# A change to a kernel

A Trainium2 kernel in raw Bass for eight cores. Each change is traced through the code before it is run; then its result is given, and at the end why.

## The inputs

From the reference program:

~~~python
D_MODEL = 1024
BATCH = 1
SEQ = 1024
DEPTH = 1
EPS = 1e-6
CONV_DIM = 512
CONV_WIDTH = 31
NSA_HEADS = 8
NSA_KV_HEADS = 2
HEAD_DIM = 64
NSA_GROUP = NSA_HEADS // NSA_KV_HEADS
NSA_Q_DIM = NSA_HEADS * HEAD_DIM
NSA_KV_DIM = NSA_KV_HEADS * HEAD_DIM
CMP_LEN = 32
CMP_STRIDE = 16
CMP_HIDDEN = 128
SEL_BLOCK = 64
SEL_TOPK = 16
WINDOW = 512
Q_BLOCK = 128
FORCE_SCORE = 1e4
LRU_DIM = 512
LRU_HEADS = 8
LRU_BLOCK = LRU_DIM // LRU_HEADS
LRU_CONV_WIDTH = 4
LRU_C = 8.0
FFN_DIM = ((-(-8 * D_MODEL // 3)) + 255) // 256 * 256
IN_SIZES = [2 * CONV_DIM, NSA_Q_DIM, 6 * NSA_KV_DIM, 3 * NSA_HEADS, LRU_DIM, LRU_DIM]
IN_DIM = sum(IN_SIZES)
IN_SPLITS = [int(v) for v in np.cumsum(IN_SIZES)[:-1]]
N_BRANCH = 3
kernel_name = "hybrid_conv_nsa_rglru_adaln"
~~~

The reference program's inputs, by name, type and shape, before any split over the cores:

~~~text
x: float32 [1, 1024, 1024]
c: float32 [1, 1024]
w_mod: float32 [1, 1024, 6144]
b_mod: float32 [1, 6144]
norm_mix: float32 [1, 1024]
norm_ffn: float32 [1, 1024]
w_in: float32 [1, 1024, 3352]
conv_w_dw: float32 [1, 31, 512]
conv_b_dw: float32 [1, 512]
conv_ln_g: float32 [1, 512]
conv_ln_b: float32 [1, 512]
conv_w_out: float32 [1, 512, 1024]
nsa_pe_k: float32 [1, 32, 64]
nsa_w_ck1: float32 [1, 2048, 128]
nsa_w_ck2: float32 [1, 128, 64]
nsa_pe_v: float32 [1, 32, 64]
nsa_w_cv1: float32 [1, 2048, 128]
nsa_w_cv2: float32 [1, 128, 64]
nsa_w_out: float32 [1, 512, 1024]
lru_w_conv: float32 [1, 4, 512]
lru_b_conv: float32 [1, 512]
lru_w_a: float32 [1, 8, 64, 64]
lru_b_a: float32 [1, 512]
lru_w_x: float32 [1, 8, 64, 64]
lru_b_x: float32 [1, 512]
lru_lam: float32 [1, 512]
lru_w_out: float32 [1, 512, 1024]
w_merge: float32 [1, 1024, 3072]
b_merge: float32 [1, 3072]
w_out: float32 [1, 1024, 1024]
w_ffn_in: float32 [1, 1024, 5632]
w_ffn_out: float32 [1, 2816, 1024]
final_norm: float32 [1024]
~~~

## The kernel

This version passes the check below. Parts that the changes do not touch are left out, as marked.

~~~python
from contextlib import ExitStack
import numpy as np
import concourse.bass as bass
from concourse import mybir
F32 = mybir.dt.float32
F32R = mybir.dt.float32r
ALU = mybir.AluOpType
ACT = mybir.ActivationFunctionType
NCORES = 8
P = 128
S = 1024
D = 1024
KT = D // P
NB = S // P
OWN = S - P
HW = 512
EPS = 1e-6
CONV = 512
CC = CONV // P
TAPS = 31
HALO = TAPS - 1
NCV = P + HALO
LTAPS = 4
HD = 64
HEADS = 8
GROUP = 4
CMP_LEN, CMP_STRIDE = 32, 16
NL = CMP_LEN // 2
NCMP = (S - CMP_LEN) // CMP_STRIDE + 1
WIN = 512
KW = WIN + P
# ... lines 32 to 35 left out
SLOPES = [2.0 ** (-8.0 * (h + 1) / HEADS) for h in range(HEADS)]
KB = 1024
C_Q = 2 * CONV
C_KV = C_Q + HEADS * HD
C_GATE = C_KV + 6 * P
C_LX = C_GATE + 3 * HEADS
# ... lines 42 to 46 left out
for _name, _len in (("valid", NB), ("keep", NB), ("b_sc0", KT), ("b_sh0", KT), ("norm_mix", KT), ("b_sc2", KT),
                    ("b_sh2", KT), ("b_g1", KT), ("b_g2", KT), ("norm_ffn", KT), ("conv_b", CC), ("ln_g", CC), ("ln_b", CC), ("lru_b", CC),
                    ("lru_ba", CC), ("lru_bx", CC), ("lam", CC), ("conv_w", CC * TAPS), ("lru_w", CC * LTAPS),
                    ("pe_k", NL), ("pe_v", NL)):
    COL[_name] = (_n, _len)
    _n += _len
NCOL = _n
# ... lines 54 to 61 stand in the diff
UNITS += [f"wo{h}{k}" for h in range(2) for k in QK]
for _i in range(NF + 2):
    if _i < NF:
        UNITS += [f"fi{_i}{k}" for k in QK]
# ... lines 66 to 76 stand in the diff
    for u in units:
        if u == AT["fi00"]:
            more = list(range(n, n + extra))
            ring = more + ring if extra_first else ring + more
        i = ring.pop(0)
        ring.append(i)
        slot[u] = i
# ... lines 84 to 86 left out
        last[i] = u
    return slot, before, count
RAW_SLOT, RAW_BEFORE, RAW_COUNT = slots(range(len(UNITS)), NRL, NRLX, True)
HI_SLOT, HI_BEFORE, _ = slots(SPLIT, NHI, NHIX, False)
MOD_REST = (("sc2", 4), ("sh2", 3), ("g1", 2), ("g2", 5))
NMP = 3
def build(nc):
    def dram(name, shape, kind="ExternalInput"):
        return nc.dram_tensor(name, shape, F32, kind=kind).ap()
    x_d = dram("x", [S, D])
    cols_d = dram("cols", [P, NCOL])
    units_d = dram("units", [PE_USED[-1], P, UW])
    wgate_d = dram("w_gate", [P, KT * 3 * HEADS])
# ... lines 100 to 105 left out
    wax_d = dram("w_ax", [CC, P, 2 * P])
    out_d = dram("out", [P, D], "ExternalOutput")
    ctx = ExitStack()
    with ctx:
        def at(name, shape, dt, kb):
            return nc.alloc_sbuf_tensor_at(name, shape, dt, offset=16512 + int(kb * KB))
        def sem(name):
            return ctx.enter_context(nc.semaphore(name))
        PS = ctx.enter_context(nc.psum_tensor("PS", [P, 8, HW], F32))
        flat = PS[:].rearrange("p b n -> p (b n)")
        HH = at("HH", [P, KT, S], F32R, 0)
        HL = at("HL", [P, KT, S], F32R, 32)
        RAWU = at("RAWU", [P, NRL, UW], F32, 64)
        LOU = at("LOU", [P, NRL, UW], F32R, 64)
        HIU = at("HIU", [P, NHI, UW], F32R, 100)
        RAWX = at("RAWX", [P, NRLX, UW], F32, 176)
        LOX = at("LOX", [P, NRLX, UW], F32R, 176)
        HIX = at("HIX", [P, NHIX, UW], F32R, 128)
        HPL = at("HPL", [P, KT, S], F32, 32)
        X = at("X", [P, NB, D], F32, 0)
        JUNK = at("JUNK", [P, D], F32, 60)
        XT = at("XT", [P, KT, S], F32, 128)
# ... lines 128 to 130 left out
        LXT = at("LXT", [P, CC, S], F32, 128)
        XR = at("XR", [P, 2, S], F32, 144)
        RA = at("RA", [P, S], F32, 152)
        RI = at("RI", [P, S], F32, 156)
        VST = at("VST", [P, S], F32, 166.5)
        VWT = at("VWT", [P, KW], F32, 170.5)
        V = at("V", [P, NB + KW // P, P], F32, 173)
        ST = at("ST", [P, NL, NCMP], F32, 179.5)
        ST2 = at("ST2", [P, NL, 2 * NCMP + 1], F32, 183.5)
        BS = at("BS", [P, S], F32, 192)
        BW = at("BW", [P, KW], F32, 196)
        BC = at("BC", [P, 64], F32, 198.5)
        HID = at("HID", [P, 2, NCMP], F32, 198.75)
        SG = at("SG", [P, CC, NCV], F32, 166.5)
# ... lines 145 to 151 stand in the diff
        QTOK = at("QTOK", [P, HW], F32, 17.5)
        QS = at("QS", [P, GROUP, P], F32, 19.5)
        KALL = at("KALL", [P, S + KW], F32, 160)
        KH = at("KH", [P, S + KW], F32R, 153)
        KL = at("KL", [P, S + KW], F32R, 160)
        QH = at("QH", [P, GROUP, P], F32R, 166.5)
        QL = at("QL", [P, GROUP, P], F32R, 17.5)
# ... lines 159 to 161 left out
        LGTOK = at("LGTOK", [P, HW], F32, 38.5)
        LGG = at("LGG", [P, CC, P], F32, 40.5)
# ... lines 164 to 166 left out
        TMP = at("TMP", [P, HW], F32, 38.5)
        YN = at("YN", [P, CC, P], F32, 140)
        CSQ = at("CSQ", [P, CC, P], F32, 142)
# ... lines 170 to 185 left out
        CO = 203.25
# ... lines 187 to 189 left out
        KC = at("KC", [P, HD], F32, CO + 2.25)
        VC = at("VC", [P, P], F32, CO + 2.5)
        GT = at("GT", [P, 3 * HEADS], F32, CO + 3)
        W2 = at("W2", [P, 2, HD], F32, CO + 3.125)
        ONES = at("ONES", [P, P], F32, CO + 3.625)
        WG = at("WG", [P, KT, 3 * HEADS], F32, 169)
# ... lines 196 to 223 left out
        raw_loaded = [sem(f"raw_loaded{i}") for i in range(NRL + NRLX)]
# ... lines 225 to 235 left out
        def unit_used(name):
            return s["w_mm"], PE_USED[AT[name]]
        def slot_free(eng, name, before):
            u = AT[name]
            if u in before:
# ... lines 241 to 243 left out
                else:
                    eng.wait_ge(*unit_used(last))
            elif u >= AT["fi00"]:
                eng.wait_ge(*unit_used("out_nsa11"))
        def raw(name):
            i = RAW_SLOT[AT[name]]
            return RAWU[:, i, :] if i < NRL else RAWX[:, i - NRL, :]
# ... lines 251 to 256 left out
        def wait_raw(eng, name):
            eng.wait_ge(raw_loaded[RAW_SLOT[AT[name]]], 16 * RAW_COUNT[AT[name]])
        def make_hi(act, name):
            wait_raw(act, name)
            slot_free(act, name, HI_BEFORE)
            act.activation(high_half(name), raw(name), ACT.Copy).then_inc(s["w_hi"], 1)
# ... lines 263 to 305 left out
        SMALL_COL = {job: 3 * HW + P * (2 + i) for u in SMALL for i, job in enumerate(SMALL[u])}
# ... lines 307 to 313 left out
        def _(sp):
# ... lines 315 to 328 left out
            def load_unit(name):
                slot_free(sp, name, RAW_BEFORE)
                src = modr_d[int(name[3]), int(name[4])] if name.startswith("mod") else units_d[PE_USED[AT[name]] - 1]
                sp.dma_start(raw(name), src).then_inc(raw_loaded[RAW_SLOT[AT[name]]], 16)
# ... lines 333 to 336 left out
            def load_mod_row(v, r):
# ... lines 338 to 340 left out
                else:
                    sp.wait_ge(s["lru_done"], CC)
                sp.dma_start(MP[n % NMP][:], modr_d[v, r]).then_inc(mp_loaded[n % NMP], 16)
            def load_b_merge(n):
                if n:
                    sp.wait_ge(s["fill_used"], FILL_AT["gate", BRANCH[n - 1], 1] + 1)
                else:
                    sp.wait_ge(*unit_used("a3"))
                    sp.wait_ge(s["own_ready"], 1)
# ... lines 350 to 358 left out
                        load_mod0(b, (i,))
                load_unit(f"lx{b}")
            for b in range(2, 4):
                load_mod0(b)
                load_unit(f"lx{b}")
            sp.dma_start(W2[:].rearrange("p a b -> p (a b)"), w2_d).then_inc(s["w2_loaded"], 16)
            load_wax(0)
# ... lines 366 to 372 stand in the diff
            for k in QK:
                load_unit(f"q{k}")
            sp.wait_ge(*unit_used("a3"))
            sp.wait_ge(s["own_ready"], 1)
            load_b_merge(0)
            fill_units = UNITS[AT["gate_lru00"]:AT["out_nsa00"]]
            for name in fill_units[0:8]:
# ... lines 380 to 392 left out
            sp.dma_start(XO[:], x_t[NB - 1]).then_inc(s["xo_loaded"], 16)
            for u in range(AT["wo00"], len(UNITS)):
                load_unit(UNITS[u])
            sp.wait_ge(*unit_used("wo13"))
            sp.dma_start(FNB[:], fnorm_d.partition_broadcast(P)).then_inc(s["fn_loaded"], 16)
            for h in range(2):
                sp.wait_ge(s["fin_row"], h + 1)
                sp.dma_start(out_d[:, h * HW:(h + 1) * HW], OUTR[:, h * HW:(h + 1) * HW]).then_inc(s["out_stored"], 16)
            sp.wait_ge(s["out_stored"], 32)
        @block.gpsimd
        def _(pool):
# ... lines 404 to 417 left out
            for o, n, b in ((BS[:], [[1, S]], -OWN), (BW[:], [[1, KW]], -WIN), (BC[:, 0:NCMP], [[CMP_STRIDE, NCMP]], CMP_LEN - 1 - OWN)):
# ... lines 419 to 421 left out
            pool.affine_select(out=BW[:], in_=BW[:], compare_op=ALU.is_ge, fill=NEG, base=-1, pattern=[[1, KW]],
                               channel_multiplier=-1).then_inc(s["table_made"], 1)
        @block.scalar
        def _(act):
            hi = lambda name: make_hi(act, name)
# ... lines 427 to 434 left out
            def turned_x(i):
                if i < HALF:
                    act.wait_ge(s["xt_mm"], i + 1)
                    act.activation(XT[:, :, i * P:(i + 1) * P], x_banks(i), ACT.Copy).then_inc(s["xt_out_act"], 1)
                else:
                    act.wait_ge(s["xt_mm"], HALF + 2 * (i - HALF) + 2)
                    act.activation(XT[:, 4:8, i * P:(i + 1) * P], x_half_bank(i, 1), ACT.Copy).then_inc(s["xt_out_act"], 1)
            def h_high(b, half):
# ... lines 443 to 446 left out
                for k in (2 * b, 2 * b + 1):
                    act.activation(HH[:, k, ps], XT[:, k, ps], ACT.Identity, bias=GSH0[:, k:k + 1],
                                   scale=GSC0[:, k:k + 1]).then_inc(s["h_hi"], 1)
# ... lines 450 to 471 left out
            hi("lx1")
# ... lines 473 to 477 left out
            for b in (2, 3):
                hi(f"lx{b}")
                h_high(b, 0)
                h_high(b, 1)
            hi("kc")
            hi("vc")
            act.wait_ge(s["lam_abs"], 1)
            act.activation(SPT[2], SPT[1], ACT.Exp, scale=-1.0).then_inc(s["lam_exp"], 1)
            act.wait_ge(s["h_lo"], 2 * KT)
            for c in range(CC):
                if c < CC - 1:
                    act.wait_ge(s["lx_mm"], c + 1)
                else:
                    act.wait_ge(*unit_used("lx3"))
                act.activation(LXT[:, c, :].rearrange("p (h n) -> p h n", h=2), PS[:, c:8:4, :], ACT.Copy).then_inc(s["lx_out"], 1)
            def put(dst, bank, n, done, out):
                act.wait_ge(*done)
                act.activation(dst, flat[:, HW * bank:HW * bank + n], ACT.Copy).then_inc(s[out], 1)
            def put_window(dst, done, out):
                act.wait_ge(*done)
                act.activation(dst.rearrange("p (h n) -> p h n", h=2), PS[:, 4:6, 0:KW // 2], ACT.Copy).then_inc(s[out], 1)
            def lru_r(c):
                act.wait_ge(s["r_mm"], c + 1)
                if c == 0:
                    act.wait_ge(s["halved"], 1)
                if c:
                    act.wait_ge(s["lru_done"], c)
                act.activation(RA[:], PS[:, 6:8, :], ACT.Tanh, bias=col("lru_ba", c), scale=0.5).then_inc(s["r_out"], 1)
            def lru_i(c):
                act.wait_ge(s["i_mm"], c + 1)
                act.activation(RI[:], PS[:, 6:8, :], ACT.Tanh, bias=col("lru_bx", c), scale=0.5).then_inc(s["i_out"], 1)
                act.wait_ge(s["r_out"], c + 1)
                act.wait_ge(s["sp_ready"], 2)
                act.activation(LXT[:, c, :], RA[:], ACT.Tanh, bias=SP4[:, c:c + 1], scale=SP4[:, c:c + 1]).then_inc(s["lru_tanh"], 1)
                act.activation(RA[:], RA[:], ACT.Exp, bias=NSP4[:, c:c + 1], scale=NSP4[:, c:c + 1]).then_inc(s["lru_exp"], 1)
            def lru_root(c):
                act.wait_ge(s["lru_v"], c + 1)
                act.activation(LXT[:, c, :], LXT[:, c, :], ACT.Sqrt, scale=0.25).then_inc(s["lru_sqrt"], 1)
            def cross(a):
                act.wait_ge(s["st_ready"], 5 * a + 5)
                for g in range(2):
                    o = 1 - g
                    act.dma_start(ST2[o * HD:(o + 1) * HD, :, g * NCMP:(g + 1) * NCMP], ST[g * HD:(g + 1) * HD]).then_inc(s["st_crossed"], 16)
            def hidden(a):
                b = 2 * a
                act.wait_ge(*unit_used("w1" + "kv"[a] + "1"))
                act.activation(CB[:, a:a + 1], PS[:, b, 2 * NCMP:2 * NCMP + 1], ACT.Copy).then_inc(s["cb_ready"], 1)
                act.wait_ge(s["cb_ready"], a + 1)
                if a:
                    act.wait_ge(s["cout_mm"], 1)
                act.activation(HID[:], PS[:, b, 0:2 * NCMP].rearrange("p (g n) -> p g n", g=2), ACT.Gelu_apprx_tanh,
# ... lines 529 to 584 stand in the diff
            act.wait_ge(s["gate_mm"], 1)
            act.activation(GT[:], PS[:, 3, 0:3 * HEADS], ACT.Tanh, scale=0.5).then_inc(s["gate_out"], 1)
            act.wait_ge(s["qt_mm"], 1)
            act.wait_ge(s["const_set"], 11)
            for j in range(GROUP):
                act.activation(QS[:, j, :], PS[:, 1, j * P:(j + 1) * P], ACT.Copy, scale=QSC[:, j:j + 1]).then_inc(s["qs_ready"], 1)
            act.wait_ge(s["cv_ready"], 2)
            for heads in Q_PARTS:
                act.wait_ge(s["qs_ready"], heads.stop)
                js = slice(heads.start, heads.stop)
                act.activation(QH[:, js], QS[:, js], ACT.Copy).then_inc(s["att_hi"], 1)
            def exps(u):
# ... lines 597 to 599 left out
                for n, (a, e) in enumerate(((0, S), (S, S + KW), (S + KW, S + KW + NCMP))):
                    act.activation(PB[:, b, a:e], PB[:, b, a:e], ACT.Exp, bias=NM[b][:, n:n + 1], scale=slope,
                                   accum_out=DEN[b][:, n:n + 1]).then_inc(s["att_ex"], 1)
            def turned_p(u, k):
# ... lines 604 to 608 left out
                act.activation(PT[:, q % 2, 0:n, :].rearrange("p a b -> p (a b)"),
                               PS[:, 4 + TI[u, k] % 2, 0:n * P], ACT.Copy).then_inc(s["att_ev"], 1)
            def turned_o(u):
                act.wait_ge(s["att_tg"], OI[u] + 1)
                act.activation(YN[:, u // 2, :], PS[:, 4 + OI[u] % 2, 0:P], ACT.Copy).then_inc(s["att_ev"], 1)
            def merge_gate(n):
                act.wait_ge(s["fill_used"], FILL_AT["gate", BRANCH[n], 1] + 1)
                act.activation(GM[:, n, :], GM[:, n, :], ACT.Tanh, scale=0.5).then_inc(s["gm_ready"], 1)
            MERGE_GATE_AT = (2, 4, 7)
            exps(0)
            for u in range(NST):
                turned_p(u, 0)
                turned_p(u, 1)
                if u == 5:
                    act.wait_ge(s["small_used"], SMALL_AT["sum",] + 1)
                    act.wait_ge(s["merged_step"], 1)
                    act.activation(CSQ[:], CACC[:], ACT.Square).then_inc(s["ln_sq"], 1)
# ... lines 626 to 634 left out
                if u == 6:
                    act.wait_ge(s["ln_norm"], CC)
                    act.activation(CSQ[:], CACC[:], ACT.Tanh).then_inc(s["ln_tanh"], 1)
# ... lines 638 to 640 left out
            act.activation(G1B[:], PS[:, 2:4, :], ACT.Copy, scale=0.5).then_inc(s["g1_ready"], 1)
# ... lines 642 to 644 left out
            act.activation(G2B[:], PS[:, 0:2, :], ACT.Copy).then_inc(s["g2_ready"], 1)
            for h in range(2):
                act.wait_ge(s["mt_mm"], h + 1)
                act.activation(MT[:, 4 * h:4 * h + 4, :].rearrange("p a b -> p (a b)"), PS[:, 2 + h, :], ACT.Copy).then_inc(s["m_out"], 1)
# ... lines 649 to 657 left out
            for k in range(KT):
                if k % 4 == 0:
                    act.wait_ge(s["x2t_mm"], k // 4 + 1)
                act.activation(HT2[:, k, :], PS[:, 4 + k // 4, (k % 4) * P:(k % 4 + 1) * P], ACT.Identity,
                               bias=GSH2[:, k:k + 1], scale=GSC2[:, k:k + 1]).then_inc(s["h2_plain"], 1)
                if k % 2 == 1:
                    act.wait_ge(s["h2_plain"], k + 1)
                    act.activation(H2H[:, k - 1:k + 1, :], HT2[:, k - 1:k + 1, :], ACT.Copy).then_inc(s["h2_hi"], 1)
            for k in QK:
                hi(f"fi1{k}")
            def silu(i):
                act.wait_ge(*unit_used(f"fi{i}3"))
# ... lines 670 to 672 left out
            def f_high(i):
                act.wait_ge(s["ft_mm"], i + 1)
                if i >= 2:
                    act.wait_ge(*unit_used(f"fo{i - 2}1"))
                act.activation(FH[:, i % 2].rearrange("p a b -> p (a b)"), PS[:, 2 + i % 2, 0:FB], ACT.Copy).then_inc(s["f_hi"], 1)
# ... lines 678 to 694 left out
        def _(pe):
# ... lines 696 to 742 left out
            for k in range(KT):
                ins = lx_products(CC - 1, k, 1)
                if k % 2 == 1:
                    ins.then_inc(s["w_mm"], 1)
            def chan(unit, spans, done=None):
                wh, wl = halves(unit, KT)
                wait_unit(pe, unit)
                for out, a, n in spans:
                    i = 0
                    for w, h in ((wh, HH), (wl, HH), (wh, HL)):
                        for k in range(KT):
                            last = pe.matmul(out, w[:, k, :], h[:, k, a:a + n], start=(i == 0), stop=(i == 3 * KT - 1))
                            i += 1
                last.then_inc(s["w_mm"], 1)
            def full(bank):
                return [(PS[:, bank + h, :], h * HW, HW) for h in range(2)]
            def windowed(bank):
                n = KW // 2
                return [(PS[:, bank + h, 0:n], OWN - WIN + h * n, n) for h in range(2)]
            def lru_gate(a, c):
                if a == 0:
                    pe.wait_ge(wax_loaded[c % 2], 16 * (c // 2 + 1))
                    if c == 0:
                        pe.wait_ge(s["lx_out"], CC)
                    else:
                        pe.wait_ge(s["i_out"], c)
                    pe.wait_ge(s["xr_ready"], c + 1)
                else:
                    pe.wait_ge(s["r_out"], c + 1)
                for half in range(2):
                    last = pe.matmul(PS[:, 6 + half, :], WAX[:, c % 2, a, :], XR[:, c % 2, half * HW:(half + 1) * HW], start=True, stop=True)
                last.then_inc(s["i_mm" if a else "r_mm"], 1)
            def compress_in(a):
                names = [f"w1{'kv'[a]}{i}" for i in range(2)]
                w = [raw(name).rearrange("p (l n) -> p l n", l=NL // 2) for name in names]
# ... lines 778 to 781 left out
                for l in range(NL):
                    last = pe.matmul(PS[:, 2 * a, 0:2 * NCMP + 1], w[l // 8][:, l % 8, :], ST2[:, l, :],
                                     start=(l == 0), stop=(l == NL - 1))
                    if l % 8 == 7:
                        last.then_inc(s["w_mm"], 1)
            def compress_out(a):
                pe.wait_ge(s["hid_ready"], a + 1)
                if a == 0:
                    pe.wait_ge(s["w2_loaded"], 16)
                for g in range(2):
                    if a == 0:
                        last = pe.matmul(PS[g * HD:(g + 1) * HD, 1, P:P + NCMP], W2[:, 0, :], HID[:, g, :], start=True, stop=True)
# ... lines 794 to 799 stand in the diff
            chan("vc", full(2))
            lru_gate(1, 0)
            chan("ks", full(4))
            lru_gate(0, 1)
            pe.wait_ge(s["ks_out"], 1)
            chan("vs", full(4))
            lru_gate(1, 1)
            compress_in(0)
# ... lines 808 to 843 stand in the diff
                    for i, k in enumerate(ks):
                        terms += [(ha, wh, i, k, cols), (hb, wh, i, k, cols), (ha, wl, i, k, cols)]
                e = len(terms) if e is None else e
                last = None
                for n in range(a, e):
                    h, w, i, k, cols = terms[n]
                    last = pe.matmul(out, h[:, k, :], w[:, i, cols], start=(n == 0), stop=(n == len(terms) - 1))
                return last
            every = slice(0, HW)
            def by_two(out, name, ha, hb, n):
# ... lines 854 to 882 stand in the diff
            for j in range(GROUP):
                last = pe.transpose(PS[:, 1, j * P:(j + 1) * P], QTOK[:, j * P:(j + 1) * P], IDENT[:])
            last.then_inc(s["qt_mm"], 1)
            def scores(u):
                j, g = divmod(u, 2)
                r = slice(g * HD, (g + 1) * HD)
                q = QS[r, j, :]
# ... lines 890 to 895 left out
                for a in range(0, S + KW, HW):
                    cols = slice(a, min(a + HW, S + KW))
                    for n, (x, y) in enumerate(((qh, KH), (qh, KL), (ql, KH))):
                        pe.matmul(flat[:, cols], x, y[r, cols], start=(n == 0), stop=(n == 2))
                pe.matmul(PS[:, 3, P:P + NCMP], q, KC[r, 0:NCMP], start=True, stop=True).then_inc(s["att_sc"], 1)
            def turn_p(u, k):
# ... lines 902 to 904 left out
                for i, (br, kt, a) in enumerate(TILES[4 * k:4 * k + 4]):
                    n = NCMP if br == 2 else P
                    last = pe.transpose(PS[0:n, 4 + t % 2, i * P:(i + 1) * P], PB[:, u % 2, a:a + n], IDENT[:])
                last.then_inc(s["att_tg"], 1)
            def values(u, k):
# ... lines 910 to 913 left out
                for n in range(4 * k, min(4 * k + 4, len(TILES))):
                    br, kt, a = TILES[n]
                    m = NCMP if br == 2 else P
                    v = VC[0:m, g * HD:(g + 1) * HD] if br == 2 else V[:, kt + NB * br, g * HD:(g + 1) * HD]
# ... lines 918 to 924 left out
            def out_products(out, b, h):
                y = {"lru": HS, "conv": CACC, "nsa": YN}[b]
                for i in range(2):
                    whole_two(out, f"out_{b}{h}", y, i, CC)
            def fill(job, part):
                kind = job[0]
                if part == 0:
                    if FILL_AT[job]:
                        pe.wait_ge(s["fill_used"], FILL_AT[job])
# ... lines 934 to 940 stand in the diff
                    out_products(PS[:, 7, :], *job[1:])
                    return
            def small(u):
                pe.wait_ge(s["att_mx"], u + 2)
                for job in SMALL[u]:
                    kind, a = job[0], SMALL_COL[job]
                    if kind == "sum":
                        pe.wait_ge(s["conv_step"], CC * TAPS)
                    else:
                        pe.wait_ge(s["ln_sq"], 1)
                    src = CACC if kind == "sum" else CSQ
                    for c in range(CC):
                        last = pe.matmul(flat[:, a:a + P], ONES[:], src[:, c, :], start=(c == 0), stop=(c == CC - 1))
                last.then_inc(s["small_mm"], 1)
            def spread(v, bank, mm):
                pe.wait_ge(s["g_diag"], v + 1)
                pe.wait_ge(s["const_set"], 1)
                for h in range(2):
                    last = pe.matmul(PS[:, bank + h, :], ONES[:], DIAG[v][:, 4 * h:4 * h + 4, :].rearrange("p a b -> p (a b)"), start=True, stop=True)
# ... lines 960 to 964 left out
            pe.wait_ge(s["lg_out"], 1)
            scores(0)
            pe.wait_ge(s["lg_gelu"], 1)
            for u in range(NST):
# ... lines 969 to 993 left out
                for job in jobs[1:]:
                    fill(job, 0)
# ... lines 996 to 1041 left out
            def ffn_out(i):
# ... lines 1043 to 1046 left out
                for m, (f, h) in enumerate(order):
# ... lines 1048 to 1052 left out
                    if m % 2 == 1:
                        last.then_inc(s["w_mm"], 1)
# ... lines 1055 to 1062 left out
        def _(dve):
            main = Chain(dve, s["dve_step"])
            link = main.link
            low = lambda name: make_low(dve, name)
# ... lines 1067 to 1101 left out
            def h_plain(b, half):
# ... lines 1103 to 1105 left out
                for k in (2 * b, 2 * b + 1):
                    dve.tensor_scalar(HPL[:, k, ps], XT[:, k, ps], GSC0[:, k:k + 1], GSH0[:, k:k + 1], ALU.mult, ALU.add).then_inc(s["h_plain"], 1)
            def h_low(b, half):
                ps = positions(half)
                for k in (2 * b, 2 * b + 1):
# ... lines 1111 to 1113 left out
                    dve.tensor_tensor(HL[:, k, ps], HPL[:, k, ps], HH[:, k, ps].bitcast(F32), ALU.subtract).then_inc(s["h_lo"], 1)
# ... lines 1115 to 1176 left out
            link(dve.tensor_scalar(z, e, 2.0, None, ALU.add))
# ... lines 1178 to 1181 left out
            for n in range(17, 1, -2):
                link(dve.scalar_tensor_tensor(p, p, 1.0 / n, z2, ALU.add, ALU.mult))
            link(dve.scalar_tensor_tensor(p, p, 1.0, z, ALU.add, ALU.mult))
            link(dve.tensor_scalar(z, SPT[0], 0.0, None, ALU.max))
            link(dve.scalar_tensor_tensor(p, p, 2.0, z, ALU.mult, ALU.add))
# ... lines 1187 to 1190 left out
            def lru_conv(c):
# ... lines 1192 to 1194 left out
                xr_chain.link(dve.tensor_tensor(tail, tail, col("valid", 0, NB).unsqueeze(2).to_broadcast([P, NB, LTAPS - 1]), ALU.mult))
                w = lambda n: col("lru_w", c * LTAPS + n)
                xr_chain.link(dve.tensor_scalar(xr, x0, w(LTAPS - 1), col("lru_b", c), ALU.mult, ALU.add))
                for sh in range(1, LTAPS):
                    ins = dve.scalar_tensor_tensor(xr[:, sh:S], x0[:, 0:S - sh], w(LTAPS - 1 - sh), xr[:, sh:S], ALU.mult, ALU.add)
# ... lines 1200 to 1205 left out
            def lru_scan(c, between=None):
                lk = lru_chain.link
                x0, xr = LXT[:, c, :], XR[:, c % 2, :]
                dve.wait_ge(s["i_out"], c + 1)
                lk(dve.scalar_tensor_tensor(RI[:], RI[:], 1.0, xr, ALU.add, ALU.mult))
                dve.wait_ge(s["lru_exp"], c + 1)
                lk(dve.tensor_tensor(xr, RA[:], RA[:], ALU.mult))
                dve.scalar_tensor_tensor(x0, xr, 1.0, x0, ALU.add, ALU.mult).then_inc(s["lru_v"], 1)
                first = RA[:].rearrange("p (b t) -> p b t", t=P)[:, :, 0]
                lk(dve.tensor_tensor(first, first, col("keep", 0, NB), ALU.mult))
                if between:
                    between()
                dve.wait_ge(s["lru_sqrt"], c + 1)
                lk(dve.tensor_tensor(RI[:], RI[:], x0, ALU.mult))
                lk(dve.tensor_tensor_scan(xr, RA[:], RI[:], 0.0, ALU.mult, ALU.add))
                dve.tensor_copy(HS[:, c, :], xr[:, OWN:S]).then_inc(s["lru_done"], 1)
            def stage(a):
                if a:
                    dve.wait_ge(*unit_used("w1k1"))
                else:
                    dve.wait_ge(*unit_used("kc"))
                for g in range(2):
                    r = slice(g * HD, (g + 1) * HD)
                    src = flat[r, 2 * HW * a:2 * HW * a + S].rearrange("p (c l o) -> p o l c", o=2, l=NL // 2)
                    for o, dst in ((g, ST2[r, :, g * NCMP:(g + 1) * NCMP]), (1 - g, ST[r])):
                        for h in range(2):
                            ins = dve.tensor_copy(dst[:, h * NL // 2:(h + 1) * NL // 2, :], src[:, o, :, h:h + NCMP])
                        ins.then_inc(s["st_ready"], 1)
                dve.tensor_copy(ST2[:, :, 2 * NCMP], col("pe_" + "kv"[a], 0, NL)).then_inc(s["st_ready"], 1)
# ... lines 1235 to 1241 stand in the diff
                dve.tensor_scalar(dst[:, :, HALO:], dst[:, :, HALO:], 0.5, None, ALU.mult).then_inc(s["cv_masked"], 1)
                dve.tensor_scalar(dst[:, :, 0:HALO], dst[:, :, 0:HALO], col("valid", NB - 2), 0.5, ALU.mult, ALU.mult).then_inc(s["cv_masked"], 1)
                dve.wait_ge(s["cv_masked"], 2 * n + 2)
            def taps(pair, a, e):
                for t in range(a, e):
                    for i in range(2):
                        n, c = 2 * (pair * TAPS + t) + i, 2 * pair + i
                        src, w = CVI[:, c, t:t + P], col("conv_w", c * TAPS + t)
                        if t == 0:
                            ins = dve.tensor_scalar(CACC[:, c, :], src, w, col("conv_b", c), ALU.mult, ALU.add)
                        else:
                            dve.wait_ge(s["conv_step"], n - 1)
                            ins = dve.scalar_tensor_tensor(CACC[:, c, :], src, w, CACC[:, c, :], ALU.mult, ALU.add)
                        ins.then_inc(s["conv_step"], 1)
            def mod_row(v, k):
                n = KT * v + k
                if v == 0:
                    w = raw(f"mod{v}{k}")
                    wait_raw(dve, f"mod{v}{k}")
# ... lines 1261 to 1268 left out
            def spread_diagonal(n):
                dve.wait_ge(s["mp_used"], KT * (n + 3))
                dve.tensor_tensor(DIAG[n][:], IDENT[:].unsqueeze(1).to_broadcast([P, KT, P]),
                                  GCOL[n].unsqueeze(2).to_broadcast([P, KT, P]), ALU.mult).then_inc(s["g_diag"], 1)
            def mod_rows(v, first, last):
                for k in range(first, last):
                    mod_row(v, k)
# ... lines 1276 to 1287 stand in the diff
            bc = BC[:, 0:8 * (NB - 1)].rearrange("p (b t) -> p b t", t=8)
            dve.tensor_tensor(bs, bs, NEGB.unsqueeze(2).to_broadcast([P, NB, P]), ALU.add)
            dve.tensor_tensor(bw, bw, NEGB[:, NB - KW // P:].unsqueeze(2).to_broadcast([P, KW // P, P]), ALU.add)
# ... lines 1291 to 1323 stand in the diff
                dve.wait_ge(s["att_hi"], part + 2)
                js = slice(Q_PARTS[part].start, Q_PARTS[part].stop)
                dve.tensor_tensor(QL[:, js], QS[:, js], QH[:, js].bitcast(F32), ALU.subtract).then_inc(s["att_lo"], 1)
            taps(0, 22, 24)
            q_low(0)
            taps(0, 24, TAPS)
            att = Chain(dve, s["att_step"])
            dve.wait_ge(s["gate_out"], 1)
            att.link(dve.tensor_scalar(GT[:], GT[:], 0.5, 0.5, ALU.mult, ALU.add))
            def maxima(u):
# ... lines 1334 to 1338 left out
                for n, (o, ps, bias) in enumerate((
                        (PB[:, b, 0:S], flat[:, 0:S], BS[:]),
                        (PB[:, b, S:S + KW], flat[:, S:S + KW], BW[:]),
                        (PB[:, b, S + KW:S + KW + NCMP], PS[:, 3, P:P + NCMP], BC[:, 0:NCMP]))):
                    dve.tensor_tensor_reduce(o, ps, bias, 1.0, -3e38, ALU.add, ALU.max, NM[b][:, n:n + 1]).then_inc(s["att_mxd"], 1)
# ... lines 1344 to 1352 left out
            def outputs(u):
# ... lines 1354 to 1360 left out
                att.link(dve.scalar_tensor_tensor(o, PS[:, 6, HD:2 * HD], r[:, 1:2], o, ALU.mult, ALU.add))
                dve.scalar_tensor_tensor(o, PS[:, 6, 2 * HD:3 * HD], r[:, 2:3], o, ALU.mult, ALU.add).then_inc(s["att_oo"], 1)
            merged = Chain(dve, s["merged_step"])
            def add_branch(n, h, ps, signal=None):
                cs = slice(h * HW, (h + 1) * HW)
                dve.wait_ge(s["gm_ready"], n + 1)
                if n == 0:
                    merged.link(dve.scalar_tensor_tensor(MERGED[:, cs], GM[:, n, cs], 1.0, ps, ALU.add, ALU.mult))
# ... lines 1369 to 1371 left out
                merged.link(dve.scalar_tensor_tensor(TMP[:], GM[:, n, cs], 1.0, ps, ALU.add, ALU.mult))
                if signal:
                    dve.sem_inc(s[signal], 1)
                merged.link(dve.tensor_tensor(MERGED[:, cs], MERGED[:, cs], TMP[:], ALU.add))
            def used(job):
                kind = job[0]
                if kind == "gate":
                    dve.wait_ge(*unit_used(f"gate_{job[1]}{job[2]}3"))
                else:
                    dve.wait_ge(*unit_used(f"out_{job[1]}{job[2]}1"))
                if kind == "gate":
                    n, h = BRANCH.index(job[1]), job[2]
                    cs = slice(h * HW, (h + 1) * HW)
                    dve.wait_ge(s["bm_loaded"], 16 * (n + 1))
                    dve.tensor_tensor(GM[:, n, cs], PS[:, 7, :], BM[:, cs], ALU.add).then_inc(s["fill_used"], 1)
                if kind == "out":
                    add_branch(BRANCH.index(job[1]), job[2], PS[:, 7, :], "fill_used")
            def small_used(u):
                n = SMALL_AT[SMALL[u][0]] + 1
                dve.wait_ge(s["small_mm"], n)
                for job in SMALL[u]:
                    kind, a = job[0], SMALL_COL[job]
# ... lines 1394 to 1403 left out
            for u in range(NST):
                if u < NST - 1:
                    maxima(u + 1)
                if u == 0:
                    dve.wait_ge(s["lg_gelu"], 1)
                    dve.wait_ge(s["lru_done"], CC)
                    dve.tensor_tensor(HS[:], HS[:], LGG[:], ALU.mult).then_inc(s["y_full"], 1)
                if u == 7:
                    dve.wait_ge(s["ln_tanh"], 1)
                    dve.scalar_tensor_tensor(CACC[:], CSQ[:], 1.0, CACC[:], ALU.add, ALU.mult).then_inc(s["ln_silu"], 1)
                if u < 4:
                    taps(1, TAPS_FIRST + u * TAPS_STEP, TAPS_FIRST + (u + 1) * TAPS_STEP)
                if u == 6:
                    dve.wait_ge(s["ln_rstd"], 1)
                    link(dve.tensor_tensor(CACC[:], CACC[:], RS[:].unsqueeze(1).to_broadcast([P, CC, P]), ALU.mult))
                    for c in range(CC):
                        dve.tensor_scalar(CACC[:, c, :], CACC[:, c, :], col("ln_g", c), col("ln_b", c), ALU.mult, ALU.add).then_inc(s["ln_norm"], 1)
# ... lines 1421 to 1432 left out
            for h in range(2):
                dve.wait_ge(*unit_used(f"out_nsa{h}1"))
# ... lines 1435 to 1439 left out
            for h in range(2):
                cs = slice(h * HW, (h + 1) * HW)
                dve.wait_ge(*unit_used(f"wo{h}3"))
                link(dve.tensor_tensor(X1[:, cs], PS[:, 4 + h, :], G1B[:, cs], ALU.mult))
                dve.tensor_tensor(X1[:, cs], X1[:, cs], XO[:, cs], ALU.add).then_inc(s["x1_ready"], 1)
# ... lines 1445 to 1477 left out
            for h in range(2):
                cs = slice(h * HW, (h + 1) * HW)
                dve.wait_ge(*unit_used(f"fo{NF - 1}{h}"))
                link(dve.tensor_tensor(OUTR[:, cs], PS[:, 6 + h, :], G2B[:, cs], ALU.mult))
                dve.tensor_tensor(X1[:, cs], X1[:, cs], OUTR[:, cs], ALU.add).then_inc(s["fin_ready"], 1)
# ... lines 1483 to 1553 left out
    for core in range(NCORES):
# ... lines 1555 to 1571 left out
~~~

## The check

Each version is built for the chip and then run in the instruction-level simulator with its race detector on. The run must end, and the outputs must be finite and agree with the reference within bounds. A version can fail by a data race, a semaphore race, a deadlock, NaN or inf, wrong values, a read of memory that it has not written, or a refusal by the build. The simulator fills memory that was never written with NaN and refuses most reads of bytes that still belong to an earlier tile.

## Change 1, to the kernel above

~~~diff
--- before.py
+++ after.py
@@ -54,8 +54,8 @@
 UW = 1024
 QK = range(4)
 UNITS = [f"lx{k}" for k in QK] + ["kc", "vc", "mod00", "mod01", "ks", "mod02", "mod03", "vs", "mod04", "mod05"]
-UNITS += ["w1k0", "w1k1", "kw", "vw", "mod06", "mod07", "w1v0", "w1v1"]
-UNITS += ["g0", "g1", "a0", "a1", "g2", "g3", "a2", "a3"]
+UNITS += ["w1k0", "w1k1", "kw", "vw", "mod06", "mod07", "g0", "g1", "a0", "a1"]
+UNITS += ["w1v0", "w1v1", "g2", "g3", "a2", "a3"]
 UNITS += [f"lg{k}" for k in QK] + [f"q{k}" for k in QK]
 UNITS += [f"gate_{b}{h}{k}" for b in BRANCH for h in range(2) for k in QK]
 UNITS += [f"out_{b}{h}{k}" for b in BRANCH for h in range(2) for k in range(2)]
@@ -66,11 +66,11 @@
     if _i >= 2:
         UNITS += [f"fo{_i - 2}{f}" for f in range(2)]
 AT = {name: u for u, name in enumerate(UNITS)}
-WHOLE = ("w1", "mod", "lg", "q", "gate_", "out_", "wo")
+WHOLE = ("w1", "mod", "g", "a", "lg", "q", "out_", "wo")
 SPLIT = [u for u, name in enumerate(UNITS) if not name.startswith(WHOLE)]
 PE_USED = np.cumsum([not name.startswith("mod") for name in UNITS]).tolist()
-NRL, NHI = 9, 6
-NRLX, NHIX = 4, 4
+NRL, NHI = 9, 4
+NRLX, NHIX = 4, 5
 def slots(units, n, extra, extra_first):
     slot, before, count, last = {}, {}, {}, {}
     ring = list(range(n))
@@ -145,7 +145,7 @@
         CVI = at("CVI", [P, CC, NCV], F32, 187.5)
         CACC = at("CACC", [P, CC, P], F32, 190)
         HS = at("HS", [P, CC, P], F32, 201.25)
-        OWNH = at("OWNH", [P, KT, P], F32, 179.5)
+        OWNW = at("OWNW", [P, KT, NCV], F32, 116)
         BM = at("BM", [P, D], F32, 58.5)
         PB = at("PB", [P, 2, 1728], F32, 0)
         PT = at("PT", [P, 2, 4, P], F32, 13.5)
@@ -366,7 +366,7 @@
             load_wax(1)
             for u in range(AT["kc"], AT["q0"]):
                 load_unit(UNITS[u])
-                if UNITS[u] in ("w1v1", "g1"):
+                if UNITS[u] in ("w1k1", "g1"):
                     load_wax(2 + (UNITS[u] == "g1"))
             sp.wait_ge(s["vt_mm"], 2)
             sp.dma_start(WG[:].rearrange("p k n -> p (k n)"), wgate_d).then_inc(s["wg_loaded"], 16)
@@ -529,56 +529,53 @@
                                bias=CB[:, a:a + 1]).then_inc(s["hid_ready"], 1)
             def gate_sigmoid(n):
                 act.wait_ge(*unit_used(f"g{2 * n + 1}"))
-                act.wait_ge(s["vt_mm"], 2)
-                src = PS[:, 4:6, 0:NCV]
-                act.activation(SG[:, 2 * n:2 * n + 2, :], src, ACT.Tanh, scale=0.5).then_inc(s["g_out"], 1)
+                if n == 0:
+                    act.wait_ge(s["vw_out"], 1)
+                a = (0, 5)[n] * HW
+                act.activation(SG[:, 2 * n:2 * n + 2, :].rearrange("p c n -> p (c n)"), flat[:, a:a + 2 * NCV], ACT.Tanh, scale=0.5).then_inc(s["g_out"], 1)
+            def keep_v(n):
+                act.wait_ge(s["vt_mm"], n + 1)
+                if n == 0:
+                    act.activation(V[:, 0:NB, :], PS[:, 4:6, :], ACT.Copy).then_inc(s["vt_out"], 1)
+                else:
+                    act.activation(V[:, NB:, :].rearrange("p k n -> p (k n)"), flat[:, 4 * HW:4 * HW + KW], ACT.Copy).then_inc(s["vt_out"], 1)
             hi("ks")
+            lru_r(0)
             hi("vs")
-            lru_r(0)
             cross(0)
             lru_i(0)
             put(KALL[:, 0:S], 4, S, unit_used("ks"), "ks_out")
+            lru_root(0)
             hi("kw")
-            lru_root(0)
+            hi("vw")
             lru_r(1)
             put(VST[:], 4, S, unit_used("vs"), "vs_out")
-            hi("vw")
             lru_i(1)
             hidden(0)
             put_window(KALL[:, S:], unit_used("kw"), "kw_out")
-            hi("g0")
+            act.wait_ge(s["cout_mm"], 1)
+            act.activation(KC[:, 0:NCMP], PS[:, 1, P:P + NCMP], ACT.Copy).then_inc(s["kvc_ready"], 1)
             lru_root(1)
             lru_r(2)
             cross(1)
             put_window(VWT[:], unit_used("vw"), "vw_out")
-            hi("g1")
-            act.wait_ge(s["cout_mm"], 1)
-            act.activation(KC[:, 0:NCMP], PS[:, 1, P:P + NCMP], ACT.Copy).then_inc(s["kvc_ready"], 1)
             lru_i(2)
-            hi("a0")
-            act.wait_ge(s["vt_mm"], 1)
-            act.activation(V[:, 0:NB, :], PS[:, 4:6, :], ACT.Copy).then_inc(s["vt_out"], 1)
-            hi("a1")
-            act.wait_ge(s["vt_mm"], 2)
-            act.activation(V[:, NB:, :].rearrange("p k n -> p (k n)"), flat[:, 4 * HW:4 * HW + KW], ACT.Copy).then_inc(s["vt_out"], 1)
+            keep_v(0)
+            gate_sigmoid(0)
             lru_root(2)
+            lru_r(3)
             hidden(1)
-            hi("g2")
-            lru_r(3)
-            gate_sigmoid(0)
+            keep_v(1)
             lru_i(3)
-            hi("g3")
             act.wait_ge(s["cout_mm"], 2)
             act.activation(VC[0:NCMP, :], PS[0:NCMP, 3, P:2 * P], ACT.Copy).then_inc(s["kvc_ready"], 1)
-            hi("a2")
-            hi("a3")
             lru_root(3)
             gate_sigmoid(1)
             act.wait_ge(*unit_used("a3"))
             act.wait_ge(s["own_ready"], 1)
+            put(LGTOK[:], 0, HW, unit_used("lg3"), "lg_out")
             act.wait_ge(s["lru_done"], CC)
             act.activation(KH[:], KALL[:], ACT.Copy).then_inc(s["att_hi"], 1)
-            put(LGTOK[:], 0, HW, unit_used("lg3"), "lg_out")
             act.wait_ge(s["lgt_mm"], 1)
             act.activation(LGG[:].rearrange("p a b -> p (a b)"), PS[:, 4, :], ACT.Gelu_apprx_tanh).then_inc(s["lg_gelu"], 1)
             put(QTOK[:], 2, HW, unit_used("q3"), "q_out")
@@ -794,6 +791,15 @@
                     else:
                         last = pe.matmul(PS[0:NCMP, 3, P + g * HD:P + (g + 1) * HD], HID[:, g, :], W2[:, 1, :], start=True, stop=True)
                 last.then_inc(s["cout_mm"], 1)
+            def conv_pair(kind, n, bank):
+                for h in range(2):
+                    name = f"{kind}{2 * n + h}"
+                    wait_raw(pe, name)
+                    w = raw(name).rearrange("p (k n) -> p k n", k=KT)
+                    a = HW * bank + NCV * h
+                    for k in range(KT):
+                        last = pe.matmul(flat[:, a:a + NCV], w[:, k, :], OWNW[:, k, :], start=(k == 0), stop=(k == KT - 1))
+                    last.then_inc(s["w_mm"], 1)
             pe.wait_ge(s["lx_out"], 2)
             chan("kc", full(0))
             lru_gate(0, 0)
@@ -808,36 +814,29 @@
             pe.wait_ge(s["vs_out"], 1)
             chan("kw", windowed(4))
             lru_gate(0, 2)
+            compress_out(0)
             pe.wait_ge(s["kw_out"], 1)
             chan("vw", windowed(4))
-            compress_out(0)
+            pe.wait_ge(s["own_ready"], 1)
+            conv_pair("g", 0, 0)
             lru_gate(1, 2)
             pe.wait_ge(s["vw_out"], 1)
             for k in range(NB):
                 last = pe.transpose(PS[:, 4 + k // 4, (k % 4) * P:(k % 4 + 1) * P], VST[:, k * P:(k + 1) * P], IDENT[:])
             last.then_inc(s["vt_mm"], 1)
+            pe.wait_ge(s["kvc_ready"], 1)
+            conv_pair("a", 0, 1)
+            lru_gate(0, 3)
             compress_in(1)
-            lru_gate(0, 3)
             pe.wait_ge(s["vt_out"], 1)
             for k in range(KW // P):
                 last = pe.transpose(PS[:, 4 + k // 4, (k % 4) * P:(k % 4 + 1) * P], VWT[:, k * P:(k + 1) * P], IDENT[:])
             last.then_inc(s["vt_mm"], 1)
-            for n in range(2):
-                if n:
-                    pe.wait_ge(s["g_out"], 1)
-                else:
-                    pe.wait_ge(s["vt_out"], 2)
-                for h in range(2):
-                    chan(f"g{2 * n + h}", [(PS[:, 4 + h, 0:NCV], OWN - HALO, NCV)])
-                if n == 0:
-                    compress_out(1)
-                    lru_gate(1, 3)
-                if n:
-                    pe.wait_ge(s["i_out"], CC)
-                else:
-                    pe.wait_ge(s["kvc_ready"], 1)
-                for h in range(2):
-                    chan(f"a{2 * n + h}", [(PS[:, (0, 6)[n] + h, 0:NCV], OWN - HALO, NCV)])
+            lru_gate(1, 3)
+            compress_out(1)
+            pe.wait_ge(s["vt_out"], 2)
+            conv_pair("g", 1, 5)
+            conv_pair("a", 1, 4)
             def rows(out, parts, ha, hb, a=0, e=None):
                 terms = []
                 for (wh, wl), ks, cols in parts:
@@ -854,29 +853,29 @@
                 wait_unit(pe, f"{name}{n}")
                 parts = [(halves(f"{name}{i}", 2), (2 * i, 2 * i + 1), every) for i in QK]
                 rows(out, parts, ha, hb, 6 * n, 6 * n + 6).then_inc(s["w_mm"], 1)
-            def whole_two(out, name, h, n, nk):
+            def whole_two(out, name, h, n, nk, first=0):
                 wait_raw(pe, f"{name}{n}")
                 w = raw(f"{name}{n}").rearrange("p (k n) -> p k n", k=2)
                 for i in range(2):
                     k = 2 * n + i
-                    last = pe.matmul(out, h[:, k, :], w[:, i, :], start=(k == 0), stop=(k == nk - 1))
+                    last = pe.matmul(out, h[:, k, first:first + P], w[:, i, :], start=(k == 0), stop=(k == nk - 1))
                 last.then_inc(s["w_mm"], 1)
             pe.wait_ge(s["own_ready"], 1)
             pe.wait_ge(s["kvc_ready"], 2)
             pe.wait_ge(s["cv_ready"], 1)
             for n in QK:
-                whole_two(PS[:, 0, :], "lg", OWNH, n, KT)
+                whole_two(PS[:, 0, :], "lg", OWNW, n, KT, HALO)
             for n in QK:
-                whole_two(PS[:, 2, :], "q", OWNH, n, KT)
+                whole_two(PS[:, 2, :], "q", OWNW, n, KT, HALO)
                 if n == 1:
                     pe.wait_ge(s["lg_out"], 1)
-                    pe.wait_ge(s["g_out"], 2)
+                    pe.wait_ge(s["cv_ready"], 2)
                     for j in range(CC):
                         last = pe.transpose(PS[:, 4, j * P:(j + 1) * P], LGTOK[:, j * P:(j + 1) * P], IDENT[:])
                     last.then_inc(s["lgt_mm"], 1)
             pe.wait_ge(s["wg_loaded"], 16)
             for k in range(KT):
-                last = pe.matmul(PS[:, 3, 0:3 * HEADS], OWNH[:, k, :], WG[:, k, :], start=(k == 0), stop=(k == KT - 1))
+                last = pe.matmul(PS[:, 3, 0:3 * HEADS], OWNW[:, k, HALO:], WG[:, k, :], start=(k == 0), stop=(k == KT - 1))
             last.then_inc(s["gate_mm"], 1)
             pe.wait_ge(s["q_out"], 1)
             pe.wait_ge(s["cv_ready"], 1)
@@ -934,7 +933,7 @@
                     else:
                         pe.wait_ge(s["cv_ready"], 2)
                 if kind == "gate":
-                    whole_two(PS[:, 7, :], f"gate_{job[1]}{job[2]}", OWNH, part, KT)
+                    whole_two(PS[:, 7, :], f"gate_{job[1]}{job[2]}", OWNW, part, KT, HALO)
                     return
                 if kind == "out":
                     pe.wait_ge(s["y_full" if job[1] == "lru" else "ln_silu"], 1)
@@ -1235,7 +1234,8 @@
             def conv_values(n):
                 dve.wait_ge(*unit_used(f"a{2 * n + 1}"))
                 dve.wait_ge(s["g_out"], n + 1)
-                src = PS[:, (0, 6)[n]:(2, 8)[n], 0:NCV]
+                a = (1, 4)[n] * HW
+                src = flat[:, a:a + 2 * NCV].rearrange("p (c n) -> p c n", c=2)
                 dst = CVI[:, 2 * n:2 * n + 2, :]
                 dve.scalar_tensor_tensor(dst, SG[:, 2 * n:2 * n + 2, :], 1.0, src, ALU.add, ALU.mult).then_inc(s["cv_ready"], 1)
                 dve.wait_ge(s["cv_ready"], n + 1)
@@ -1276,12 +1276,13 @@
             def ffn_scale():
                 dve.wait_ge(s["mp_used"], KT)
                 link(dve.tensor_tensor(GSC2, GSC2, col("norm_ffn", 0, KT), ALU.mult))
+            dve.tensor_tensor(OWNW[:], HH[:, :, OWN - HALO:S].bitcast(F32), HL[:, :, OWN - HALO:S].bitcast(F32), ALU.add).then_inc(s["own_ready"], 1)
             lru_conv(0)
             low("ks")
             lru_conv(1)
-            mod_rows(0, 0, 4)
             low("vs")
             stage(0)
+            mod_rows(0, 0, 4)
             dve.wait_ge(s["table_made"], 1)
             bs = BS[:].rearrange("p (b t) -> p b t", t=P)
             bw = BW[:].rearrange("p (b t) -> p b t", t=P)
@@ -1291,33 +1292,20 @@
             link(dve.tensor_tensor(bc, bc, NEGB[:, 0:NB - 1].unsqueeze(2).to_broadcast([P, NB - 1, 8]), ALU.add))
             dve.wait_ge(s["const_set"], 11)
             link(dve.tensor_tensor(ROWOK, ROWOK, col("valid", NB - 2), ALU.max))
-            low("kw")
-            mod_rows(0, 4, 6)
-            lru_scan(0)
-            low("vw")
+            def window_lows():
+                low("kw")
+                low("vw")
+            lru_scan(0, window_lows)
             lru_conv(2)
-            mod_rows(0, 6, 8)
-            low("g0")
+            mod_rows(0, 4, 8)
             lru_scan(1, lambda: stage(1))
-            low("g1")
             lru_conv(3)
-            low("a0")
             ffn_scale()
-            low("a1")
-            lru_scan(2)
-            low("g2")
-            low("g3")
-            dve.wait_ge(*unit_used("w1v1"))
-            dve.tensor_tensor(OWNH[:], HH[:, :, OWN:S].bitcast(F32), HL[:, :, OWN:S].bitcast(F32), ALU.add).then_inc(s["own_ready"], 1)
-            def conv_first():
-                conv_values(0)
-                low("a2")
-                low("a3")
-                taps(0, 0, 6)
-            lru_scan(3, conv_first)
-            taps(0, 6, 11)
+            lru_scan(2, lambda: conv_values(0))
+            taps(0, 0, 8)
+            lru_scan(3, lambda: taps(0, 8, 14))
             conv_values(1)
-            taps(0, 11, 22)
+            taps(0, 14, 22)
             dve.wait_ge(s["att_hi"], 1)
             dve.tensor_tensor(KL[:], KALL[:], KH[:].bitcast(F32), ALU.subtract).then_inc(s["att_lo"], 1)
             def q_low(part):
~~~

### Trace

1. The hunks in order.
- UNITS: g0, g1, a0, a1 now stand before w1v0, w1v1. This moves their RAW slots and w_mm counts.
- WHOLE gains "g" and "a", so these units leave SPLIT. NHI goes 6→4 and NHIX 4→5.
- OWNH (179.5 KiB) becomes OWNW [P, 8, 158] at 116.
- load_wax(2) now follows w1k1.
- ACT: the hi() calls for g/a go, gate_sigmoid reads flat from bank 0 or 5, keep_v is new, and the order changes.
- PE: conv_pair is new and writes two 158-column outputs into one bank (g0/1→0, a0/1→1, g2/3→5, a2/3→4). compress_out(0), compress_in(1) and gate(·,3) move.
- whole_two gets `first`; lg, q, gate_ and the WG product read OWNW.
- DVE: conv_values reads bank 1 or 4, OWNW is written first, and the lows, mod_rows, stage, conv_values and taps move.

2. Does the w_mm order match UNITS? PE completes vc, ks, vs, w1k0, w1k1, kw, vw, g0, g1, a0, a1, w1v0, w1v1, g2, g3, a2, a3, lg. That is exactly the new list without the mod units, so `PE_USED[AT[name]]` remains meaningful.

3. HI slots: with four slots, lx0–3 take 0–3, kc 0, vc 1, ks 2, vs 3, kw 0, vw 1. hi("kc") now follows use of lx0, which PE reaches in the CC-1 pass. The printed hi's for lx and h_high calls all precede hi("kc"). The DVE order around low("kc") is left out. kw waits for kc and vw for vc, both early on PE. HIU ends at 100+16 = 116, and OWNW spans 5056 bytes to about 120.94, below HIX at 128. HIX now reaches 148; what else lives at 144–148 that late is in left-out lines, apart from XT and XR, which are dead by then.

4. RAW ring: slot = u mod 9, so each load waits for unit u−9. kw(16) needs mod01, vw(17) ks, mod06(18) mod02, g0(20) vs, g1(21) mod04, a1(23) w1k0, w1v1(25) kw, a3(29) g0. Can DVE stall? mod_rows(0,0,4) comes before scan 0, whose window_lows needs kw and vw. kw follows mod01, and vw follows ks on PE. mod_rows(0,4,8) needs mod06/07, which follow mod02/03. No cycle there.

5. Engine cycle through the LRU: ACT has lru_r(0), hi vs, cross(0), lru_i(0), ks_out, root(0), hi kw, hi vw, lru_r(1). Scan 0 needs lru_sqrt 1 and both hi's, all ahead of lru_r(1), which waits for lru_done 1. PE gate(0,2) needs conv 2 after scan 0, which is met. hidden(0) needs w1k1, which PE reaches before compress_out(0) waits for hid_ready. Scan 1 runs stage(1) between and waits for root(1), which ACT reaches after KC (cout_mm 1 is before PE waits for kw_out). The trip for c=2: lru_i(2) needs i_mm 3, keep_v(0) needs vt_mm 1, gate_sigmoid(0) needs g1; all are ahead on PE. The last trip: lru_r(3) needs lru_done 3, hence scan 2 with conv_values(0), which needs a1 and g_out 1. Both are available without lru_r(3). No deadlock appears in the printed lines.

6. PSUM: conv_pair's second start=True clears bits over the whole bank. Per the Trainium skill's PSUM page, first_mm clears the has_written bits and not the data, and the first 158 columns are already complete, so nothing is lost. 316 columns fit in 512. Bank 0: hidden(0)'s read is closed by hid_ready in compress_out(0), which precedes g0. Bank 1: KC's read is closed by `pe.wait_ge(s["kvc_ready"], 1)`. Banks 4 and 5 for the second pair: `pe.wait_ge(s["vt_out"], 2)`. lg into bank 0 follows cv_ready 1, which follows g_out 1. The LG transpose into bank 4 follows cv_ready 2.

7. SBUF for SG: 166.5 to 168.97 overlaps VST at 166.5–170.5. keep_v(0) waits for vt_mm 1 ahead of gate_sigmoid(0) on ACT, so VST's readers are finished. V starts at 173.

8. SBUF for CVI: it spans 187.5 KiB plus 4·158·4 = 2528 bytes, to 189.97. ST2 is at 183.5 with shape [P, 16, 127] (NCMP = 63), so 16·127·4 = 8128 bytes, to about 191.44. The two overlap, and so do CACC (190–192) and ST2. Question: is every ST2 reader finished before conv_values(0) writes CVI?

The reader is compress_in(1): `pe.matmul(PS[:, 2 * a, 0:2 * NCMP + 1], w[l // 8][:, l % 8, :], ST2[:, l, :], ...)`. CVI begins 4096 bytes into ST2. At 508 bytes per l that is row 8. Channels 0 and 1 fill 1264 bytes, so rows l = 8, 9 and 10 are struck.

The writer's waits are `dve.wait_ge(*unit_used(f"a{2 * n + 1}"))` and `dve.wait_ge(s["g_out"], n + 1)`. In the earlier UNITS, a1 came after w1v1, so its count implied compress_in(1) complete. Now a1's count is reached before w1v0, and PE still has gate(0,3) and all of compress_in(1) to issue.

9. Does another wait order them? Scan 2's front part waits for i_out 3 and lru_exp 3, which need i_mm 3 from gate(1,2), issued before a0. g_out 1 needs g1, vw_out and, through keep_v(0), vt_mm 1; all precede compress_in(1). The removed DVE line `dve.wait_ge(*unit_used("w1v1"))`, formerly before OWNH, was another guard, and it has gone. compress_in's left-out lines 778–781 are on PE and cannot hold DVE back. Nothing on ACT before gate_sigmoid(0) follows w1v1, since hidden(1) comes after it.

10. The following taps(0, 0, 8) write CACC channels 0 and 1 at 190–191, rows l = 13 and beyond. Before them scan 2 completes with lru_sqrt 3; root(2) stands before hidden(1) on ACT, so this adds no order either. ST2 writes by stage(1) and cross(1) are also involved: the cross DMA's landing is awaited by neither ACT's later work nor DVE before CVI is written.

11. Remaining places: OWNW is read by lg, q and gate_ with first = HALO = 30, so columns 30–157 are the own 128. LGTOK at 38.5 lies in HL and is written after a3 and own_ready. The earlier DVE lines that cover HL's completion before the OWNW sum are left out.

12. Ranking: the CVI write against compress_in(1)'s ST2 reads, with CACC behind it, has no ordering edge on any schedule. Corrupted compressed values could follow from the same fault, but the race detector should report the unordered accesses first. Forecast: a data race.

Verdict before the run: it fails with a data race (chance of passing: 5 in 100).

### Result

The version failed with a data race.

~~~text
RaceCondition: Single-core race (core 0)
WRITE(CVI_77) without proper synchronization with prior op READ(ST2_71) which is PE instruction #625, but this WRITE is only synchronized with PE instructions through #614.
Prior Instruction I-2002 :  PE Matmult out=[dt.float32@PS_set+1024:[[4096, 128], [1, 127]]] in=[dt.float32@ST2_71_set+1016:[[2032, 128], [1, 127]], dt.float32@RAWU_51_set+7168:[[9216, 128], [1, 128]]] start_tensor_calc=False stop_tensor_calc=False tile_size=(128, 128) tile_position=(0, 0) 
Current Instruction I-3693 : DVE TensorScalarPtr wait:S[g_out]>=1 out=[dt.float32@CVI_77_set:[[632, 128], [1, 316]]] in=[dt.float32@SG_76_set:[[632, 128], [1, 316]], 1, dt.float32@PS_set+512:[[4096, 128], [1, 316]]] op0=AluOpType.add reverse0=False op1=AluOpType.mult reverse1=False apply_transpose=False is_tensor_scalar_addr=False is_scalar_tensor_tensor=True is_tensor_tensor_scan=False negate_second_output=False  update:S[cv_ready]++1
~~~

## Trying a fix

Steps 8 to 10 found it. `CVI_77` is the write in `conv_values(0)` (DVE I-3693); `ST2_71` is read by `compress_in(1)` (PE I-2002, instruction #625). Offset 1016 bytes is row 2, channel 127 still pending; the wait reaches only #614, a1's end.

~~~diff
--- before.py
+++ after.py
@@ -1233,5 +1233,5 @@
                 dve.tensor_copy(ST2[:, :, 2 * NCMP], col("pe_" + "kv"[a], 0, NL)).then_inc(s["st_ready"], 1)
             def conv_values(n):
-                dve.wait_ge(*unit_used(f"a{2 * n + 1}"))
+                dve.wait_ge(*unit_used("a3" if n else "w1v1"))
                 dve.wait_ge(s["g_out"], n + 1)
                 a = (1, 4)[n] * HW
~~~

The count of w1v1 lies above that of a1, so the wait covers both products and every `ST2` read before `CVI` and `CACC` are written. PE reaches `compress_in(1)` through `lru_gate(0, 3)`, which needs `i_out` 3 and `lru_conv(3)`, both earlier than this wait, so a deadlock is unlikely. The risk is a later fault now uncovered, such as another tenant of 144 to 148 KiB under the longer `HIX`. Chance of passing: 80 in 100.

The patched version passed the check.

The run confirms that DVE's wait for `w1v1` orders the `CVI` and `CACC` writes after `compress_in(1)`; the patched version was not run on a chip. It cures the race, keeps the new unit order, and gives up the overlap of `conv_values(0)` and the rest of scan 2 with `compress_in(1)`. The try's "row 2, channel 127" is false: 1016 counts elements, 8·127, so row 8. The numbers fit #614 as the end of a1: the two matmuls of `lru_gate(0, 3)` and rows 0 to 8 of `compress_in(1)` make eleven, up to #625.

## Why change 1 failed

The deciding rule, from the Trainium skill's architecture page, is that engines run in parallel and unsynchronised access to the same memory is a real hazard. In the passing kernel `compress_in(1)` preceded the `a` units on PE, and DVE ran `dve.wait_ge(*unit_used("w1v1"))` before `conv_values(0)`; the change removed both. A chip could read conv data as compression input (not run).

The trace in hindsight. The forecast was right, and by the real cause. Steps 8 and 9 decided it: the byte overlap, then the search for another wait. Both hold when the unit indices, sizes and overlapped rows are recomputed.

Step 10's `CACC` overlap with rows from 13 on, and the unawaited `cross(1)` landing, were not named by the message. The patched version covers the first, since `taps(0, 0, 8)` follows the new wait on DVE. It likely covers the second too, through waits in the left-out lines of `compress_in`. Steps 3, 9 and 11 touched left-out lines, but the finding did not depend on them.

To carry over. When a change reorders units on one engine, list every buffer that shares bytes with another and check that the later writer is still ordered after the last read and the last write of the earlier buffer. A removed wait may have guarded such an overlap, although its own line names neither buffer.
